# A change to a kernel

A Trainium2 kernel in Tile for eight cores. Each change is traced through the code before it is run; then its result is given, and at the end why.

## The inputs

From the reference program:

~~~python
D_MODEL = 1024
BATCH = 1
SEQ = 512
DEPTH = 2
N_GROUPS = 4
MIX_WIDTH = D_MODEL
GROUP_WIDTH = MIX_WIDTH // N_GROUPS
HEAD_DIM = 64
GROUP_HEADS = GROUP_WIDTH // HEAD_DIM
Q_BLOCK = 128
MLA_Q_LORA = 192
MLA_KV_LORA = 128
MLA_NOPE_DIM = 64
MLA_ROPE_DIM = 32
MLA_V_DIM = HEAD_DIM
ROPE_THETA = 10000.0
IDX_HEADS = 4
IDX_DIM = 32
DSA_TOPK = 256
NSA_KV_DIM = HEAD_DIM
CMP_LEN = 32
CMP_STRIDE = 16
SEL_LEN = 64
SEL_TOPN = 16
WINDOW = 512
EPS = 1e-6
NEG_INF = -1e30
kernel_name = "hymba_mla_fox_dsa_nsa_adaln"
PROJ_WIDTH = sum(w for _, w in SEGMENTS)
_drawn_inputs = setup_float32
def setup_float32(seed: int = 0) -> dict:
    key = jax.random.key(0)
    ks = jax.random.split(key, 20)
    f32 = jnp.float32
    nrm = lambda k, shape, s: jax.random.normal(k, shape, f32) * s
    D = D_MODEL
    return {
        "x": nrm(ks[0], (BATCH, SEQ, D), 1.0),
        "c": nrm(ks[1], (BATCH, D), 1.0),
        "rms_g": 1.0 + nrm(ks[2], (DEPTH, D), 0.05),
        "w_ada": nrm(ks[3], (DEPTH, D, 3 * D), 0.5 * D ** -0.5),
        "b_ada": nrm(ks[4], (DEPTH, 3 * D), 0.01),
        "w_in": nrm(ks[5], (DEPTH, D, PROJ_WIDTH), D ** -0.5),
        "mla_q_norm": 1.0 + nrm(ks[6], (DEPTH, MLA_Q_LORA), 0.05),
        "mla_w_uq": nrm(ks[7], (DEPTH, MLA_Q_LORA, GROUP_HEADS * (MLA_NOPE_DIM + MLA_ROPE_DIM)), MLA_Q_LORA ** -0.5),
        "mla_kv_norm": 1.0 + nrm(ks[8], (DEPTH, MLA_KV_LORA), 0.05),
        "mla_w_ukv": nrm(ks[9], (DEPTH, MLA_KV_LORA, GROUP_HEADS * (MLA_NOPE_DIM + MLA_V_DIM)), MLA_KV_LORA ** -0.5),
        "fox_b_f": 3.0 + nrm(ks[10], (DEPTH, GROUP_HEADS), 0.5),
        "nsa_cmp_pos": nrm(ks[11], (DEPTH, 2, CMP_LEN, NSA_KV_DIM), 0.1),
        "nsa_cmp_w1": nrm(ks[12], (DEPTH, 2, CMP_LEN * NSA_KV_DIM, NSA_KV_DIM), (CMP_LEN * NSA_KV_DIM) ** -0.5),
        "nsa_cmp_w2": nrm(ks[13], (DEPTH, 2, NSA_KV_DIM, NSA_KV_DIM), NSA_KV_DIM ** -0.5),
        "out_norm_g": 1.0 + nrm(ks[14], (DEPTH, MIX_WIDTH), 0.05),
        "w_out": nrm(ks[15], (DEPTH, MIX_WIDTH, D), MIX_WIDTH ** -0.5),
        "final_g": 1.0 + nrm(ks[16], (D,), 0.05),
    }
def setup_float32(seed=0):
    import zlib
    import numpy as np
    out = dict(_drawn_inputs(seed))
    spreads = {}
    factors = {'b_ada': 2.789,
     'mla_q_norm': 8.0,
     'mla_kv_norm': 5.253,
     'fox_b_f': 11.797,
     'nsa_cmp_pos': 4.664,
     'out_norm_g': 3.214}
    for name, (base, spread) in spreads.items():
        noise = np.random.default_rng([zlib.crc32(name.encode()), seed]).standard_normal(out[name].shape)
        drawn = base * np.exp(spread * noise) if base else spread * noise
        out[name] = __import__('jax').numpy.asarray(drawn.astype(out[name].dtype))
    for name, factor in factors.items():
        out[name] = (out[name] * factor).astype(out[name].dtype)
    return out
def setup_inputs():
    return {k: jnp.asarray(v).astype(jnp.bfloat16) for k, v in setup_float32(0).items()}
~~~

## The kernel

This version passes the check below. Parts that the changes do not touch are left out, as marked.

~~~python
import numpy as np
import concourse.bass as bass
from concourse import mybir
BF = mybir.dt.bfloat16
F32 = mybir.dt.float32
AF = mybir.ActivationFunctionType
ALU = mybir.AluOpType
AX = mybir.AxisListType.X
NEG = -1.0e30
EPS = 1e-6
R8 = [list(range(8))]
C_QLAT, C_LAT, C_KR = 0, 192, 320
C_FQ, C_FK, C_FV, C_FF = 352, 608, 864, 1120
C_DQ, C_DK, C_DV = 1124, 1380, 1636
# ... lines 15 to 17 left out
CHUNKS = [(1892, 2312), (0, 352), (2312, 2708), (608, 1124), (1380, 1892), (352, 608), (1124, 1380), (2708, 3732)]
# ... lines 19 to 21 left out
def _tables():
# ... lines 23 to 25 left out
    cb = np.zeros((128, 704), np.float32)
    cb[:, 0:128] = np.eye(128)
    lf = np.zeros((128, 2, 128), np.float32)
# ... lines 29 to 50 left out
    pcl = np.zeros((8, 4, 512), np.float32)
# ... lines 52 to 71 left out
def kernel(tc, ins, outs):
    nc = tc.nc
    cb_t, pcb_t, pcf_t, pcl_t = _tables()
    cb_d = nc.inline_tensor(cb_t, name="tab_cb")
    pcb_d = nc.inline_tensor(pcb_t, name="tab_pcb")
    pcf_d = nc.inline_tensor(pcf_t, name="tab_pcf")
    pcl_d = nc.inline_tensor(pcl_t, name="tab_pcl")
# ... lines 79 to 85 left out
class _K:
    def __init__(self, tc, nc, ins, outs, cp, wp, sb, pS, pT, pO, pM):
        self.tc, self.nc, self.ins, self.outs = tc, nc, ins, outs
        self.cp, self.wp, self.sb = cp, wp, sb
        self.pS, self.pT, self.pO, self.pM = pS, pT, pO, pM
    def S(self, shape=None, dt=F32):
        return self.pS.tile(shape or [128, 512], dt, name="psS", tag="S")
    def T(self, shape, dt=BF):
        return self.pT.tile(shape, dt, name="psT", tag="T")
    def O(self, shape, dt=F32):
        return self.pO.tile(shape, dt, name="psO", tag="O")
# ... lines 97 to 120 stand in the diff
        d["uq1"] = wp.tile([128, 384], BF, name=f"uq1_{l}")
        d["uq2"] = wp.tile([64, 384], BF, name=f"uq2_{l}")
        d["ukv"] = wp.tile([128, 512], BF, name=f"ukv_{l}")
        nc.sync.dma_start(d["uq1"][:], ins["mla_w_uq"][l, 0:128, :])
        nc.sync.dma_start(d["uq2"][:], ins["mla_w_uq"][l, 128:192, :])
        nc.sync.dma_start(d["ukv"][:], ins["mla_w_ukv"][l])
        d["c1"] = wp.tile([128, 2, 16, 64], BF, name=f"c1_{l}", tag="c1")
        d["c2"] = wp.tile([64, 2, 64], BF, name=f"c2_{l}")
        d["cpos"] = wp.tile([16, 2, 128], BF, name=f"cpos_{l}")
        return d
    def load_cmp_w(self, l):
        nc, ins, d = self.nc, self.ins, self.SW[l]
        nc.sync.dma_start(d["cpos"][:], ins["nsa_cmp_pos"][l].rearrange("a (j t) d -> j a (t d)", t=2))
        nc.sync.dma_start(d["c2"][:], ins["nsa_cmp_w2"][l].rearrange("a k n -> k a n"))
        for a in range(2):
            nc.sync.dma_start(d["c1"][:, a], ins["nsa_cmp_w1"][l, a].rearrange("(j p) n -> p j n", p=128))
# ... lines 137 to 154 stand in the diff
        nc.scalar.dma_start(vr[50:52, :], ins["mla_q_norm"][:, 0:128])
        nc.scalar.dma_start(vr[52:54, 0:64], ins["mla_q_norm"][:, 128:192])
# ... lines 157 to 190 stand in the diff
        self.pairid = cb[:, 640:704]
        self.augr_nsa, self.pcf, self.pcl = augr_nsa, pcf, pcl
        pair = cp.tile([128, 128], F32, name="pair")
        nc.vector.tensor_copy(pair[:, 0:64], self.pairid)
        nc.vector.tensor_copy(pair[:, 64:128], self.pairid)
# ... lines 196 to 203 stand in the diff
            g["idx"] = cp.tile([96, 8, 64], BF, name=f"g_idx{l}")
            g["augm"] = cp.tile([128, 512], BF, name=f"g_augm{l}")
            g["lf"] = cp.tile([4, 8, 64], F32, name=f"g_lf{l}")
            g["k1"] = cp.tile([128, 3, 8, 64], BF, name=f"g_k1{l}")
            g["cmp"] = cp.tile([128, 2, 8, 32], BF, name=f"g_cmp{l}")
            g["k2"] = cp.tile([128, 4, 8, 64], BF, name=f"g_k2{l}")
            g["v1"] = cp.tile([128, 8, 260], BF, name=f"g_v1{l}")
            g["v2"] = cp.tile([128, 8, 260], BF, name=f"g_v2{l}")
            g["mod"] = cp.tile([128, 8, 3], F32, name=f"g_mod{l}")
            nc.gpsimd.tensor_copy(g["augm"][0:64], augr_nsa[0:64, 0:512])
            G.append(g)
        self.G = G
# ... lines 216 to 221 left out
        self.qblk = cp.tile([128, 4, 128], BF, name="qblk")
        nc.gpsimd.memset(self.qblk[:], 0.0)
        self.augl_mla = cp.tile([128, 2, 128], BF, name="augl_mla")
        nc.gpsimd.tensor_copy(self.augl_mla[0:64], self.aug_al[0:64])
        self.augr_fox = cp.tile([100, 512], BF, name="augr_fox")
        nc.gpsimd.memset(self.augr_fox[:], 0.0)
        nc.gpsimd.tensor_copy(self.augr_fox[0:64], augr_nsa[0:64, 0:512])
        self.augr_dsa = cp.tile([66, 512], BF, name="augr_dsa")
        nc.gpsimd.tensor_copy(self.augr_dsa[64:66], augr_nsa[64:66, 0:512])
        self.vp = []
# ... lines 232 to 246 left out
        nc.vector.tensor_scalar(t2[:], t2[:], 1.0, None, ALU.add)
        nc.vector.reciprocal(t2[:], t2[:])
        nc.vector.tensor_tensor(t2[:], t1[:], t2[:], ALU.mult)
        sc = cp.tile([128, 8, 2], BF, name="sc")
        nc.vector.tensor_copy(sc[:, :, 0], t2[:])
        nc.vector.tensor_tensor(sc[:, :, 1], t2[:], sc[:, :, 0], ALU.subtract)
        x = cp.tile([128, 512], F32, name="x0")
        nc.vector.tensor_copy(x[:], xb[:])
# ... lines 255 to 267 stand in the diff
            self.bcast(yall[:], y[:], "R p f -> S p R f")
        for h in range(2):
            nc.sync.dma_start(self.outs[0][0, :, h * 512:(h + 1) * 512].rearrange("(r t) c -> t r c", r=8),
                              yall[h * 64:(h + 1) * 64])
    def bcast(self, dst, src, pat, acq=None):
        s = self.sems.pop(0)
        inc = self.cc.remote_dma_broadcast_einops(dst, src, remote_sem=s, repeat=pat)
        self.cc.wait_inc(s, inc, acquire=[dst if acq is None else acq])
    def mod(self, l, wada, sc):
        nc, sb = self.nc, self.sb
        ps = self.M([128, 3, 2])
        for b in range(3):
            for k in range(8):
                nc.tensor.matmul(ps[:, b], wada[:, k, b * 128:(b + 1) * 128], sc[:, k], start=(k == 0), stop=(k == 7))
        m = self.cp.tile([128, 3], F32, name=f"mod{l}")
        nc.vector.tensor_tensor(m[:], ps[:, :, 0], self.vt[:, 40 + 3 * l:43 + 3 * l], ALU.add)
        nc.vector.tensor_tensor(m[:], ps[:, :, 1], m[:], ALU.add)
        self.bcast(self.G[l]["mod"][:], m[:], "R p c -> S p R c")
    def mod_post(self, l):
        nc = self.nc
        mt = self.G[l]["mod"][:].rearrange("p r c -> p (r c)")
        a = self.cp.tile([128, 8], F32, name=f"moda{l}")
        nc.vector.scalar_tensor_tensor(a[:], mt[:, 8:16], 1.0, self.vt[:, 8 * l:8 * l + 8], ALU.add, ALU.mult)
        return a, mt[:, 0:8], mt[:, 16:24]
# ... lines 292 to 299 left out
        g = self.cp.tile([128, 512], F32, name=f"gate{l}", tag="gate")
        nc.scalar.copy(g[:], ps[:])
        return g
    def prep(self, l):
        nc, sb, d, vt = self.nc, self.sb, self.SW[l], self.vt
# ... lines 305 to 315 left out
        wc1 = self.wp.tile([128, 2, 512], BF, name=f"wc1_{l}")
        wc2 = self.wp.tile([64, 2, 512], BF, name=f"wc2_{l}")
# ... lines 318 to 322 left out
        ps = self.S()
        for h in range(4):
            nc.tensor.matmul(ps[0:64, h * 128:(h + 1) * 128], uqT[:, h, 128:192], ukT[:, h, :], start=True, stop=True)
        nc.scalar.copy(wc2[:, 0], ps[0:64])
        nc.vector.tensor_tensor(wc2[:, 1], ps[0:64], wc2[:, 0], ALU.subtract)
        wr1 = self.wp.tile([128, 4, 32], BF, name=f"wr1_{l}")
        wr2 = self.wp.tile([64, 4, 32], BF, name=f"wr2_{l}")
        for wr, uq in ((wr1, d["uq1"]), (wr2, d["uq2"])):
# ... lines 331 to 340 stand in the diff
        pT = sb.tile([128, 2, 16], BF, name="cposT", tag="cposT")
        nc.scalar.copy(pT[:], pp[:])
        ps = self.M([64, 2])
        for a in range(2):
            for j in range(16):
# ... lines 346 to 352 stand in the diff
        ss = sb.tile([128, 1], F32, name="ss", tag="ss")
        nc.scalar.activation(junk[:], x[:], AF.Square, accum_out=ss[:])
        ps = self.M([128, 1])
        nc.tensor.matmul(ps[:], self.pair[:], ss[:], start=True, stop=True)
        r = sb.tile([128, 1], F32, name="rr", tag="rr")
        nc.vector.tensor_scalar(r[:], ps[:], 1.0 / n, EPS, ALU.mult, ALU.add)
        nc.scalar.activation(r[:], r[:], AF.Ln)
        nc.scalar.activation(r[:], r[:], AF.Exp, scale=-0.5)
# ... lines 361 to 363 left out
    def projT(self, l, out, c0, n, w=None, hi=False, cut=None):
        w = self.w(l, c0, n) if w is None else w
        hs = self.hp(hi)
        for k in range(8):
            for i, h in enumerate(hs):
                self.nc.tensor.matmul(out, w[:, k, :], h[:, k, :] if cut is None else h[:].rearrange("p k (i t) -> p k t i", t=2)[:, k, cut, :],
                                      start=(k == 0 and i == 0), stop=(k == 7 and i == len(hs) - 1))
    def projTM(self, l, out, segs, hi=False):
        hs = self.hp(hi)
        for k in range(8):
            for i, h in enumerate(hs):
# ... lines 375 to 399 stand in the diff
        nc.vector.tensor_tensor(hL[:], hF[:], hT[:], ALU.subtract)
        self.hT, self.hL = hT, hL
        ps = self.M([32, 64])
        self.projT(l, ps[:], C_IK, 32, hi=True)
        ip = sb.tile([96, 64], BF, name="ip", tag="ip")
        nc.scalar.copy(ip[0:32], ps[:])
        nc.scalar.copy(ip[64:96], ps[:])
        nc.vector.tensor_tensor(ip[32:64], ps[:], ip[0:32], ALU.subtract)
# ... lines 408 to 411 left out
        iq = sb.tile([96, 256], BF, name="iq", tag="iq")
# ... lines 413 to 421 left out
        nc.vector.tensor_scalar(wcol[64:128], pgv[64:128, :, 1], 0.5, None, ALU.mult)
        gl = sb.tile([128, 6], F32, name="gl", tag="gl")
        nc.vector.tensor_scalar(gl[:], pg[:, 4:10], -40.0, None, ALU.max)
        wpm = sb.tile([128, 2, 64], F32, name="wpm", tag="wpm")
        for t in range(2):
            nc.vector.tensor_scalar(wpm[:, t, :], self.pairid, wcol[:, t:t + 1], None, ALU.mult)
        nc.scalar.activation(gl[:], gl[:], AF.Exp, scale=-1.0)
        nc.gpsimd.tensor_scalar(gl[:], gl[:], 1.0, None, ALU.add)
# ... lines 430 to 435 stand in the diff
            for i, h in enumerate(hs):
                nc.tensor.matmul(ps[0:64, 0:320], h[:, k, :], self.w(l, C_QLAT, 320)[:, k, :],
                                 start=(k == 0 and i == 0), stop=(k == 7 and i == len(hs) - 1))
        st = sb.tile([64, 2], F32, name="st", tag="st")
        jk = sb.tile([64, 192], F32, name="jk", tag="jk")
        nc.scalar.activation(jk[:, 0:128], ps[0:64, 192:320], AF.Square, accum_out=st[:, 1:2])
        nc.scalar.activation(jk[:], ps[0:64, 0:192], AF.Square, accum_out=st[:, 0:1])
        nc.vector.tensor_scalar(st[:, 0:1], st[:, 0:1], 1.0 / 192, EPS, ALU.mult, ALU.add)
# ... lines 444 to 449 left out
        pt = self.T([128, 3, 64], F32)
# ... lines 451 to 468 left out
        pv = self.S([128, 256])
# ... lines 470 to 476 left out
        pk = self.S([128, 2, 64])
# ... lines 478 to 489 left out
        self.projT(l, pr[64:96, 0, :], C_KR, 32, hi=P)
        self.projT(l, pr[64:96, 1, :], 0, 0, w=d["wkr"][:], hi=P)
        cos, sin = self.pcf[64:96, 0:64], self.pcf[64:96, 64:128]
        kt = sb.tile([96, 2, 64], F32, name="kt", tag="kt")
        nc.vector.tensor_tensor(kt[64:96, 0], pr[64:96, 0], cos, ALU.mult)
        nc.vector.tensor_tensor(kt[64:96, 1], pr[64:96, 1], sin, ALU.mult)
        kpe = sb.tile([128, 64], BF, name="kpe", tag="kpe")
        nc.vector.tensor_tensor(kt[64:96, 0], kt[64:96, 0], kt[64:96, 1], ALU.add)
# ... lines 498 to 536 stand in the diff
                self.projT(l, pq[t * 64:(t + 1) * 64, h, :], C_NQ + 64 * h, 64, hi=P)
        nq = sb.tile([128, 2, 128], BF, name="nq", tag="nq")
        nc.scalar.mul(nq[:].rearrange("p a b -> p (a b)"), pq[:].rearrange("p a b -> p (a b)"), 0.125)
        pq = self.S([128, 4, 64])
        combos = ((0, 0), (0, 1), (1, 0))
        for h in range(4):
            for i, (a_, b_) in enumerate(combos):
                hc = slice(h * 128, (h + 1) * 128)
                nc.tensor.matmul(pq[:, h, :], d["wc1"][:, a_, hc], ql1[:, b_], start=(i == 0), stop=False)
                nc.tensor.matmul(pq[:, h, :], d["wc2"][:, a_, hc], ql2[:, b_], start=False, stop=(i == 2))
        qm = sb.tile([128, 2, 256], BF, name="qm", tag="qm")
# ... lines 548 to 553 left out
        for i, (w1, w2) in enumerate(((u1, u2), (d["wr1"], d["wr2"]))):
# ... lines 555 to 558 left out
        qt = sb.tile([96, 2, 4, 64], F32, name="qt", tag="qt")
        nc.vector.tensor_tensor(qt[64:96, 0], pr[64:96, 0], cos.unsqueeze(1).broadcast_to([32, 4, 64]), ALU.mult)
        nc.vector.tensor_tensor(qt[64:96, 1], pr[64:96, 1], sin.unsqueeze(1).broadcast_to([32, 4, 64]), ALU.mult)
# ... lines 562 to 567 stand in the diff
                zc = self.w(l, C_Z, 1024)[:, k, :].rearrange("p (m c) -> p m c", m=4)[:, :, h * 128:(h + 1) * 128]
                nc.tensor.matmul(pz[h * 64:(h + 1) * 64, :], hT[:, k, :], zc, start=(k == 0), stop=(k == 7))
        zs = sb.tile([128, 512], F32, name="zs", tag="qt")
        nc.vector.tensor_scalar(zs[:], pz[:], -40.0, None, ALU.max)
        ze = sb.tile([128, 512], F32, name="ze", tag="ze")
        nc.scalar.activation(ze[:], zs[:], AF.Exp, scale=-1.0)
        nc.scalar.activation(ze[:], ze[:], AF.Ln, bias=1.0)
# ... lines 575 to 608 stand in the diff
        nc.vector.tensor_scalar(r4[:], ps[:], 1.0 / 256, EPS, ALU.mult, ALU.add)
        nc.scalar.activation(r4[:], r4[:], AF.Ln)
        nc.scalar.activation(r4[:], r4[:], AF.Exp, scale=-0.5)
        szv = sz[:].rearrange("p (m c) -> p m c", m=4)
        odt, idn = (F32, self.identf[:]) if P else (BF, self.ident)
        og = sb.tile([128, 4, 128], odt, name="og", tag="hF")
        pt = self.T([128, 4, 2, 64], odt)
# ... lines 616 to 631 left out
        po = self.S()
        for i, o in enumerate(oTs):
# ... lines 634 to 636 left out
                                     start=(k == 0 and i == 0), stop=(k == 7 and i == len(oTs) - 1))
        t = sb.tile([128, 512], F32, name="resid", tag="junk")
# ... lines 639 to 645 stand in the diff
            s = self.S()
            n = len(mms[t])
            for i, (lt, rh) in enumerate(mms[t]):
                nc.tensor.matmul(s[:], lt, rh, start=(i == 0), stop=(i == n - 1))
            nm = sb.tile([128, 1], F32, name="nm", tag="nm", bufs=4)
            nc.vector.tensor_reduce(nm[:], s[:], AX, ALU.max, negate=True)
# ... lines 652 to 664 stand in the diff
                for t in range(2):
                    sl = slice(t * 64, (t + 1) * 64)
                    v = vseg(hh) * 65
# ... lines 668 to 673 stand in the diff
        for t in range(2):
            sl = slice(t * 64, (t + 1) * 64)
# ... lines 676 to 682 stand in the diff
        for t in range(2):
# ... lines 684 to 695 stand in the diff
            pairs = G["cmp"][:, a].rearrange("p r c -> p (r c)")
            for j in range(16):
                nc.tensor.matmul(ps[:, a, :], d["c1"][:, a, j, :], pairs[:, j:j + 8 * 30 + 1:8], start=(j == 0), stop=(j == 15))
        hx = sb.tile([64, 2, 31], F32, name="hx", tag="hx")
        for a in range(2):
            nc.vector.tensor_scalar(hx[:, a], ps[:, a], d["cbias"][:, a:a + 1], -40.0, ALU.add, ALU.max)
        he = sb.tile([64, 2, 31], F32, name="he", tag="he")
        nc.scalar.activation(he[:], hx[:], AF.Exp, scale=-1.0)
        nc.scalar.activation(he[:], he[:], AF.Ln, bias=1.0)
# ... lines 705 to 710 stand in the diff
        kc = sb.tile([64, 31], BF, name="kc", tag="kc")
        nc.scalar.copy(kc[:], ps[:, 0, 0:31])
        nc.vector.tensor_copy(self.vc[:, 0:64], ps[0:31, 1, :])
        s = self.S([128, 2, 32])
        for t in range(2):
            nc.tensor.matmul(s[:, t, 0:31], nq[0:64, t, :], kc[:], start=True, stop=False)
            nc.tensor.matmul(s[:, t, 0:31], self.aug_al[0:66, t, :], self.augr_nsa[:, 512:543], start=False, stop=True)
        nm = sb.tile([128, 2], F32, name="nmc", tag="nmc")
        nc.vector.tensor_reduce(nm[:], s[:, :, 0:31], AX, ALU.max, negate=True)
# ... lines 720 to 725 stand in the diff
        ptS = sb.tile([31, 2, 128], BF, name="ptc", tag="ptc")
        nc.vector.tensor_copy(ptS[:], pt[:])
        O = [self.O([128, 2, 65]), self.O([128, 2, 65])]
# ... lines 729 to 735 stand in the diff
        nc.gpsimd.tensor_tensor(lm[:], G["lf"][:].rearrange("p r c -> p (r c)"), self.pcl[:], ALU.mult)
        cs = sb.tile([4, 512], F32, name="cs", tag="ze")
        nc.vector.tensor_tensor_scan(cs[:], lm[:], lm[:], 0.0, ALU.add, ALU.bypass)
        nc.gpsimd.tensor_scalar(lm[:], cs[:], -1.0, cs[:, 511:512], ALU.mult, ALU.add)
        hi = sb.tile([4, 512], BF, name="hi", tag="hi")
        nc.gpsimd.tensor_copy(hi[:], lm[:])
        nc.gpsimd.tensor_copy(self.augr_fox[64:68], hi[:])
        nc.gpsimd.tensor_tensor(self.augr_fox[96:100], lm[:], hi[:], ALU.subtract)
    def topk_scores(self, l, iq, wpm):
        nc, sb, G = self.nc, self.sb, self.G[l]
        rel = []
        for t in range(2):
            s = self.S()
            nc.tensor.matmul(s[:], iq[:, t * 128:(t + 1) * 128], G["idx"][:].rearrange("p r c -> p (r c)"), start=True, stop=True)
            rl = sb.tile([128, 512], F32, name="rl", tag="rl", bufs=2)
            nc.scalar.activation(rl[:], s[:], AF.Relu)
            rel.append(rl)
        s = self.S([128, 256])
        for t in range(3):
            for h in range(2):
                ks = slice(h * 256, (h + 1) * 256)
                if t < 2:
                    nc.tensor.matmul(s[h * 64:(h + 1) * 64, :], wpm[:, t, :], rel[t][:, ks], start=(t == 0), stop=False)
                else:
                    nc.tensor.matmul(s[h * 64:(h + 1) * 64, :], self.ident[0:64, 0:64], self.augr_nsa[0:64, ks], start=False, stop=True)
        sc = sb.tile([128, 256], F32, name="sc_i", tag="sc_i")
        nc.scalar.copy(sc[:], s[:])
        wk = sb.tile([128, 256], F32, name="wk", tag="wk")
# ... lines 764 to 775 stand in the diff
        bx = sb.tile([64, 129], F32, name="bx", tag="bx")
        nc.vector.tensor_copy(bx[:], top[64:128, :])
        by = sb.tile([64, 129], F32, name="by", tag="by")
        nc.vector.tensor_tensor(by[:], top[0:64, :], bx[:, ::-1], ALU.min)
# ... lines 780 to 801 left out
~~~

## The check

Each version is built for the chip and then run in the instruction-level simulator with its race detector on. The run must end, and the outputs must be finite and agree with the reference within bounds. A version can fail by a data race, a semaphore race, a deadlock, NaN or inf, wrong values, a read of memory that it has not written, or a refusal by the build. The simulator fills memory that was never written with NaN and refuses most reads of bytes that still belong to an earlier tile. Tile gives a tile its slot at its first write; tiles of one tag take their slots in the order in which the code first writes them, while other ready work may be reordered; a deadlock over slots is found when the kernel is built.

## Change 1, to the kernel above

~~~diff
--- before.py
+++ after.py
@@ -97,24 +97,31 @@
     def M(self, shape, dt=F32):
         return self.pM.tile(shape, dt, name="psM", tag="M")
     def w(self, l, c0, n):
-        for (a, b), t in zip(CHUNKS, self.W[l]):
+        for i, (a, b) in enumerate(CHUNKS):
             if a <= c0 and c0 + n <= b:
-                return t[:, :, c0 - a:c0 - a + n]
+                return self.W[l][i][:, :, c0 - a:c0 - a + n]
         raise AssertionError((c0, n))
-    def load_w(self, l):
+    def gate(self, t):
+        n = self.ngate
+        self.ngate += 1
+        if t.dtype == F32:
+            self.nc.sync.dma_start(self.gate_t[0:1, n:n + 1], t)
+        else:
+            self.nc.sync.dma_start(self.gate_b[0:1, n:n + 1], t)
+    def load_w(self, l, which):
         nc = self.nc
-        Wl = []
-        for i, (a, b) in enumerate(CHUNKS):
+        Wl = self.W.setdefault(l, {})
+        for i in which:
+            a, b = CHUNKS[i]
             n = b - a
             t = self.wp.tile([128, 8, n], BF, name=f"w{i}_{l}", tag="wzo" if i == 7 else f"w{i}", bufs=2 if i == 0 else 1)
             src = self.ins["w_in"][l, :, a:b].rearrange("(k p) n -> p k n", p=128)
             if n > 600:
-                nc.sync.dma_start(t[:, 0:4, :], src[:, 0:4, :])
-                nc.sync.dma_start(t[:, 4:8, :], src[:, 4:8, :])
+                for q in range(4):
+                    nc.sync.dma_start(t[:, 2 * q:2 * q + 2, :], src[:, 2 * q:2 * q + 2, :])
             else:
                 nc.sync.dma_start(t[:], src)
-            Wl.append(t)
-        self.W[l] = Wl
+            Wl[i] = t
     def load_small_w(self, l):
         nc, wp, ins = self.nc, self.wp, self.ins
         d = {}
@@ -137,18 +144,20 @@
     def load_wout(self, l):
         t = self.wp.tile([128, 8, 1024], BF, name=f"wout_{l}", tag="wzo")
         src = self.ins["w_out"][l].rearrange("(k p) n -> p k n", p=128)
-        self.nc.sync.dma_start(t[:, 0:4], src[:, 0:4])
-        self.nc.sync.dma_start(t[:, 4:8], src[:, 4:8])
+        for q in range(4):
+            self.nc.sync.dma_start(t[:, 2 * q:2 * q + 2], src[:, 2 * q:2 * q + 2])
         self.WO[l] = t
     def run(self, cb_d, pcb_d, pcf_d, pcl_d):
         nc, tc, ins, cp, wp, sb = self.nc, self.tc, self.ins, self.cp, self.wp, self.sb
         self.W, self.WO, self.SW = {}, {}, {}
+        wada = [wp.tile([128, 8, 384], BF, name=f"wada{l}", tag="wada") for l in range(2)]
+        nc.sync.dma_start(wada[0][:], ins["w_ada"][0].rearrange("(k p) n -> p k n", p=128))
         vr = cp.tile([64, 128], BF, name="vr")
         nc.gpsimd.memset(vr[:], 0.0)
+        cb = cp.tile([128, 704], BF, name="cb")
         nc.scalar.dma_start(vr[32:40, :], ins["c"][0].rearrange("(k p) -> k p", p=128))
+        nc.scalar.dma_start(cb[:], cb_d[:, :])
         nc.scalar.dma_start(vr[40:46, :], ins["b_ada"].rearrange("l (b p) -> (l b) p", p=128))
-        cb = cp.tile([128, 704], BF, name="cb")
-        nc.scalar.dma_start(cb[:], cb_d[:, :])
         nc.scalar.dma_start(vr[0:16, :], ins["rms_g"].rearrange("l (k p) -> (l k) p", p=128))
         nc.scalar.dma_start(vr[16:32, :], ins["out_norm_g"].rearrange("l (k p) -> (l k) p", p=128))
         nc.scalar.dma_start(vr[48:50, :], ins["mla_kv_norm"][:, :])
@@ -157,34 +166,17 @@
         xb = sb.tile([128, 512], BF, name="xb")
         for h in range(2):
             nc.sync.dma_start(xb[h * 64:(h + 1) * 64, :], ins["x"][0, :, h * 512:(h + 1) * 512])
-        wada = []
-        for l in range(2):
-            t = wp.tile([128, 8, 384], BF, name=f"wada{l}", tag="wada")
-            wada.append(t)
-        nc.sync.dma_start(wada[0][:], ins["w_ada"][0].rearrange("(k p) n -> p k n", p=128))
         pid = nc.sync.partition_id()
         augr_nsa = cp.tile([66, 544], BF, name="augr_nsa")
         nc.sync.dma_start(augr_nsa[:], pcb_d[bass.ds(pid * 66, 66), :])
         pcf = cp.tile([128, 129], F32, name="pcf")
         nc.sync.dma_start(pcf[:], pcf_d[bass.ds(pid * 128, 128), :])
         pcl = cp.tile([4, 512], F32, name="pcl")
-        nc.sync.dma_start(pcl[:], pcl_d[bass.ds(pid * 4, 4), :])
         fbT = cp.tile([4, 2], BF, name="fbT")
-        with nc.allow_non_contiguous_dma(reason="eight elements"):
-            nc.sync.dma_start(fbT[:], ins["fox_b_f"].rearrange("l h -> h l"))
         self.SW[0] = self.load_small_w(0)
-        self.load_w(0)
-        self.load_cmp_w(0)
-        nc.sync.dma_start(wada[1][:], ins["w_ada"][1].rearrange("(k p) n -> p k n", p=128))
-        self.load_wout(0)
-        fgb = cp.tile([128, 512], BF, name="fgb")
-        self.SW[1] = self.load_small_w(1)
-        self.load_w(1)
-        self.load_cmp_w(1)
-        self.load_wout(1)
-        for h in range(2):
-            nc.sync.dma_start(fgb[h * 64:(h + 1) * 64, :],
-                              ins["final_g"][h * 512:(h + 1) * 512].unsqueeze(0).broadcast_to([64, 512]))
+        self.gate_t = cp.tile([1, 64], F32, name="gate_t")
+        self.ngate = 0
+        self.load_w(0, [0, 1])
         self.ident = cb[:, 0:128]
         self.aug_fox = cb[:, 128:384].rearrange("p (t c) -> p t c", t=2)
         self.aug_al = cb[:, 384:640].rearrange("p (t c) -> p t c", t=2)
@@ -196,8 +188,7 @@
         self.pair = pair
         self.identf = cp.tile([128, 128], F32, name="identf")
         nc.vector.tensor_copy(self.identf[:], self.ident)
-        self.fbT = cp.tile([4, 2], F32, name="fbTf")
-        nc.gpsimd.tensor_copy(self.fbT[:], fbT[:])
+        self.gate_b = cp.tile([1, 64], BF, name="gate_b")
         G = []
         for l in range(2):
             g = {}
@@ -255,13 +246,43 @@
         with tc.collective(replica_groups=R8, shared_outs=shared, sems=2 * 9 + 1) as cc:
             self.cc = cc
             self.sems = list(cc.sems)
-            for l in range(2):
-                self.mod(l, wada[l], sc)
-                if l == 0:
-                    self.prep(0)
-                    x = self.layer(0, x)
-                else:
-                    x = self.layer(1, x)
+            self.mod(0, wada[0], sc)
+            self.prep(0)
+            self.gate(self.G[0]["mod"][0:1, 7, 2:3])
+            self.load_w(0, [2])
+            nc.sync.dma_start(pcl[:], pcl_d[bass.ds(pid * 4, 4), :])
+            with nc.allow_non_contiguous_dma(reason="eight elements"):
+                nc.sync.dma_start(fbT[:], ins["fox_b_f"].rearrange("l h -> h l"))
+            self.fbT = cp.tile([4, 2], F32, name="fbTf")
+            nc.gpsimd.tensor_copy(self.fbT[:], fbT[:])
+            self.gate(self.W[0][1][0:1, 7, 351:352])
+            self.load_w(0, [3])
+            self.gate(self.W[0][2][0:1, 7, 395:396])
+            self.load_w(0, [4])
+            self.gate(self.W[0][3][0:1, 7, 515:516])
+            self.load_w(0, [5, 6])
+            self.gate(self.W[0][4][0:1, 7, 511:512])
+            self.load_cmp_w(0)
+            self.SW[1] = self.load_small_w(1)
+            self.gate(self.W[0][6][0:1, 7, 255:256])
+            self.load_w(0, [7])
+            fgb = cp.tile([128, 512], BF, name="fgb")
+            for h in range(2):
+                nc.sync.dma_start(fgb[h * 64:(h + 1) * 64, :],
+                                  ins["final_g"][h * 512:(h + 1) * 512].unsqueeze(0).broadcast_to([64, 512]))
+            nc.sync.dma_start(wada[1][:], ins["w_ada"][1].rearrange("(k p) n -> p k n", p=128))
+            self.load_w(1, [0])
+            def after_k():
+                self.mod(1, wada[1], sc)
+                self.prep(1)
+            def after_z():
+                self.gate(self.G[0]["v2"][0:1, 7, 259:260])
+                self.load_wout(0)
+                self.load_w(1, [1, 2, 3, 4, 5, 6])
+                self.load_cmp_w(1)
+            x = self.layer(0, x, after_k, after_z)
+            self.load_w(1, [7])
+            x = self.layer(1, x, lambda: None, lambda: self.load_wout(1))
             r = self.rms_scale(x, 1024.0)
             y = sb.tile([128, 512], BF, name="y")
             nc.vector.scalar_tensor_tensor(y[:], x[:], r[:], fgb[:], ALU.mult, ALU.mult)
@@ -331,10 +352,9 @@
             v = uq[:].rearrange("p (h c) -> p h c", h=4)
             nc.gpsimd.tensor_scalar(wr[:, :, 0:16], v[:, :, 80:96], -1.0, None, ALU.mult)
             nc.gpsimd.tensor_copy(wr[:, :, 16:32], v[:, :, 64:80])
-        kr = self.w(l, C_KR, 32)
-        wkr = self.wp.tile([128, 8, 32], BF, name=f"wkr_{l}")
-        nc.gpsimd.tensor_scalar(wkr[:, :, 0:16], kr[:, :, 16:32], -1.0, None, ALU.mult)
-        nc.gpsimd.tensor_copy(wkr[:, :, 16:32], kr[:, :, 0:16])
+        d.update(wc1=wc1, wc2=wc2, wr1=wr1, wr2=wr2)
+    def prep_cmp(self, l):
+        nc, sb, d = self.nc, self.sb, self.SW[l]
         pp = self.T([128, 2, 16])
         for a in range(2):
             nc.tensor.transpose(pp[:, a, :], d["cpos"][:, a, :], self.ident[0:16, 0:16])
@@ -346,7 +366,7 @@
                 nc.tensor.matmul(ps[:, a:a + 1], d["c1"][:, a, j, :], pT[:, a, j:j + 1], start=(j == 0), stop=(j == 15))
         cbias = self.wp.tile([64, 2], F32, name=f"cbias_{l}")
         nc.scalar.copy(cbias[:], ps[:])
-        d.update(wc1=wc1, wc2=wc2, wr1=wr1, wr2=wr2, wkr=wkr, cbias=cbias)
+        d.update(cbias=cbias)
     def rms_scale(self, x, n):
         nc, sb = self.nc, self.sb
         junk = sb.tile([128, 512], F32, name="junk", tag="junk")
@@ -375,25 +395,27 @@
                 for g, (c0, n) in enumerate(segs):
                     self.nc.tensor.matmul(out[g * 64:(g + 1) * 64], h[:, k, :], self.w(l, c0, n)[:, k, :],
                                           start=(k == 0 and i == 0), stop=(k == 7 and i == len(hs) - 1))
-    def layer(self, l, x):
+    def layer(self, l, x, after_k, after_z):
         nc, tc, sb, cp, G = self.nc, self.tc, self.sb, self.cp, self.G[l]
         d = self.SW[l]
-        a, shift, gate = self.mod_post(l)
         r = self.rms_scale(x, 1024.0)
         P = l == 0
         xn = sb.tile([128, 512], F32, name="xn", tag="xn")
         nc.vector.tensor_scalar(xn[:], x[:], r[:], None, ALU.mult)
-        pt = self.T([128, 4, 2, 64], F32)
-        for j in range(4):
-            nc.tensor.transpose(pt[:, j].rearrange("p a b -> p (a b)"), xn[:, j * 128:(j + 1) * 128], self.identf[:])
         hF = sb.tile([128, 8, 64], F32, name="hF", tag="hF")
-        for j in range(4):
-            for h in range(2):
-                k = h * 4 + j
-                if j % 2 == 0:
-                    nc.vector.tensor_scalar(hF[:, k, :], pt[:, j, h, :], a[:, k:k + 1], shift[:, k:k + 1], ALU.mult, ALU.add)
-                else:
-                    nc.scalar.activation(hF[:, k, :], pt[:, j, h, :], AF.Identity, bias=shift[:, k:k + 1], scale=a[:, k:k + 1])
+        a, shift, gate = self.mod_post(l)
+        for g in range(2):
+            pt = self.T([128, 2, 2, 64], F32)
+            for i in range(2):
+                j = 2 * g + i
+                nc.tensor.transpose(pt[:, i].rearrange("p a b -> p (a b)"), xn[:, j * 128:(j + 1) * 128], self.identf[:])
+            for i in range(2):
+                for h in range(2):
+                    k = h * 4 + 2 * g + i
+                    if g == 0:
+                        nc.vector.tensor_scalar(hF[:, k, :], pt[:, i, h, :], a[:, k:k + 1], shift[:, k:k + 1], ALU.mult, ALU.add)
+                    else:
+                        nc.scalar.activation(hF[:, k, :], pt[:, i, h, :], AF.Identity, bias=shift[:, k:k + 1], scale=a[:, k:k + 1])
         hT = sb.tile([128, 8, 64], BF, name="hT", tag="hT")
         hL = sb.tile([128, 8, 64], BF, name="hL", tag="hL")
         nc.vector.tensor_copy(hT[:], hF[:])
@@ -430,6 +452,11 @@
         gts = sb.tile([128, 2, 3], F32, name="gts", tag="gts")
         nc.vector.reciprocal(gts[:].rearrange("p a b -> p (a b)"), gl[:])
         nc.gpsimd.tensor_scalar(gts[:, :, 0], gts[:, :, 0], self.pcf[:, 128:129], None, ALU.mult)
+        kr = self.w(l, C_KR, 32)
+        wkr = self.wp.tile([128, 8, 32], BF, name=f"wkr_{l}")
+        nc.gpsimd.tensor_scalar(wkr[:, :, 0:16], kr[:, :, 16:32], -1.0, None, ALU.mult)
+        nc.gpsimd.tensor_copy(wkr[:, :, 16:32], kr[:, :, 0:16])
+        d["wkr"] = wkr
         ps = self.S()
         hs = self.hp(P)
         for k in range(8):
@@ -498,39 +525,6 @@
         nc.vector.tensor_copy(kpe[64:96], kt[64:96, 0])
         nc.vector.tensor_tensor(kpe[96:128], kt[64:96, 0], kpe[64:96], ALU.subtract)
         self.bcast(G["augm"][64:128].rearrange("p (r c) -> p r c", r=8), kpe[64:128], "R p c -> S p R c", acq=G["augm"][64:128])
-        self.topk_scores(l, iq, wpm)
-        pk = self.S([128, 4, 64])
-        for b in range(2):
-            self.projT(l, pk[:, b, :], C_FK + 128 * b, 128, hi=P)
-        pf = self.M([4, 64])
-        self.projT(l, pf[:], C_FF, 4, hi=P)
-        for b in range(2):
-            self.projT(l, pk[:, 2 + b, :], C_DK + 128 * b, 128, hi=P)
-        kp2 = sb.tile([128, 4, 64], BF, name="kp2", tag="kp2")
-        nc.scalar.copy(kp2[:], pk[:])
-        self.bcast(G["k2"][:], kp2[:], "R p a c -> S p a R c")
-        pv = self.S([128, 256])
-        self.projTM(l, pv[:, 0:128], [(C_FV, 128), (C_FV + 128, 128)], hi=P)
-        self.projTM(l, pv[:, 128:256], [(C_DV, 128), (C_DV + 128, 128)], hi=P)
-        nc.scalar.copy(self.vp[1][:, :, 0:64], pv[:].rearrange("p (s c) -> p s c", s=4))
-        self.bcast(G["v2"][:], self.vp[1][:].rearrange("p s c -> p (s c)"), "R p f -> S p R f")
-        zf = sb.tile([4, 64], F32, name="zf", tag="zf")
-        za = sb.tile([4, 64], F32, name="za", tag="za")
-        nc.scalar.activation(zf[:], pf[:], AF.Identity, bias=self.fbT[:, l:l + 1])
-        nc.scalar.activation(za[:], zf[:], AF.Abs)
-        nc.scalar.activation(za[:], za[:], AF.Exp, scale=-1.0)
-        nc.scalar.activation(za[:], za[:], AF.Ln, bias=1.0)
-        nc.gpsimd.tensor_scalar(zf[:], zf[:], 0.0, None, ALU.min)
-        lp = sb.tile([4, 64], F32, name="lp", tag="lp")
-        nc.gpsimd.tensor_tensor(lp[:], zf[:], za[:], ALU.subtract)
-        self.bcast(G["lf"][:], lp[:], "R p c -> S p R c")
-        pq = self.S([128, 4, 64])
-        for b in range(2):
-            self.projT(l, pq[:, b, :], C_FQ + 128 * b, 128, hi=P)
-        for b in range(2):
-            self.projT(l, pq[:, 2 + b, :], C_DQ + 128 * b, 128, hi=P)
-        nc.scalar.mul(self.qblk[0:64, :, 0:64], pq[0:64], 0.125)
-        nc.vector.tensor_scalar(self.qblk[64:128, :, 64:128], pq[64:128], 0.125, None, ALU.mult)
         pq = self.S([128, 4, 64])
         for h in range(4):
             for t in range(2):
@@ -562,6 +556,69 @@
         nc.gpsimd.tensor_tensor(self.augl_mla[64:96].rearrange("p t c -> p (t c)"),
                                 qt[64:96, 0].rearrange("p h c -> p (h c)"), qt[64:96, 1].rearrange("p h c -> p (h c)"), ALU.add)
         nc.gpsimd.tensor_copy(self.augl_mla[96:128], self.augl_mla[64:96])
+        self.topk_scores(l, iq, wpm)
+        pk = self.S([128, 4, 64])
+        for b in range(2):
+            self.projT(l, pk[:, b, :], C_FK + 128 * b, 128, hi=P)
+        pf = self.M([4, 64])
+        self.projT(l, pf[:], C_FF, 4, hi=P)
+        for b in range(2):
+            self.projT(l, pk[:, 2 + b, :], C_DK + 128 * b, 128, hi=P)
+        kp2 = sb.tile([128, 4, 64], BF, name="kp2", tag="kp2")
+        nc.scalar.copy(kp2[:], pk[:])
+        self.pump(2)
+        self.bcast(G["k2"][:], kp2[:], "R p a c -> S p a R c")
+        pv = self.S([128, 256])
+        self.projTM(l, pv[:, 0:128], [(C_FV, 128), (C_FV + 128, 128)], hi=P)
+        self.projTM(l, pv[:, 128:256], [(C_DV, 128), (C_DV + 128, 128)], hi=P)
+        nc.scalar.copy(self.vp[1][:, :, 0:64], pv[:].rearrange("p (s c) -> p s c", s=4))
+        self.bcast(G["v2"][:], self.vp[1][:].rearrange("p s c -> p (s c)"), "R p f -> S p R f")
+        zf = sb.tile([4, 64], F32, name="zf", tag="zf")
+        za = sb.tile([4, 64], F32, name="za", tag="za")
+        nc.scalar.activation(zf[:], pf[:], AF.Identity, bias=self.fbT[:, l:l + 1])
+        nc.scalar.activation(za[:], zf[:], AF.Abs)
+        nc.scalar.activation(za[:], za[:], AF.Exp, scale=-1.0)
+        nc.scalar.activation(za[:], za[:], AF.Ln, bias=1.0)
+        nc.gpsimd.tensor_scalar(zf[:], zf[:], 0.0, None, ALU.min)
+        lp = sb.tile([4, 64], F32, name="lp", tag="lp")
+        nc.gpsimd.tensor_tensor(lp[:], zf[:], za[:], ALU.subtract)
+        self.bcast(G["lf"][:], lp[:], "R p c -> S p R c")
+        after_k()
+        oall = sb.tile([128, 4, 128], F32, name="oall", tag="oall")
+        self.oall = oall
+        sq = sb.tile([128, 4, 128], F32, name="junk2", tag="junk")
+        ss = sb.tile([128, 4], F32, name="ss4", tag="ss4")
+        def square(m):
+            nc.scalar.activation(sq[:, m], oall[:, m], AF.Square, accum_out=ss[:, m:m + 1])
+        def nsa(part):
+            return [[(nq[part, t, :], G["k1"][part, 1]), (self.aug_al[0:66, t, :], self.augr_nsa[:, 0:512])] for t in range(2)]
+        s_sel = self.att_a(nsa(slice(0, 64)))
+        self.pump(1)
+        pq = self.S([128, 4, 64])
+        for b in range(2):
+            self.projT(l, pq[:, b, :], C_FQ + 128 * b, 128, hi=P)
+        for b in range(2):
+            self.projT(l, pq[:, 2 + b, :], C_DQ + 128 * b, 128, hi=P)
+        nc.scalar.mul(self.qblk[0:64, :, 0:64], pq[0:64], 0.125)
+        nc.vector.tensor_scalar(self.qblk[64:128, :, 64:128], pq[64:128], 0.125, None, ALU.mult)
+        self.pump(1)
+        s_win = self.att_a(nsa(slice(64, 128)))
+        t_sel = self.att_b(s_sel)
+        self.pump(1)
+        self.prep_cmp(l)
+        cm = self.cmp_hidden(l)
+        O = self.att_c(t_sel, G["v1"], lambda h: 2)
+        self.fin_nsa(O, gts, 1, first=True)
+        self.pump(1)
+        s_mla = self.att_a([[(qm[:, 0, t * 128:(t + 1) * 128], G["k1"][:, 0]), (qm[:, 0, t * 128:(t + 1) * 128], G["k1"][:, 2]),
+                             (qm[:, 1, t * 128:(t + 1) * 128], G["k1"][:, 0]), (self.augl_mla[:, t, :], G["augm"][:])] for t in range(2)])
+        t_win = self.att_b(s_win)
+        self.pump(1)
+        cm = self.cmp_scores(l, cm, nq)
+        O = self.att_c(t_win, G["v1"], lambda h: 3)
+        self.fin_nsa(O, gts, 2)
+        self.pump(1)
+        self.fox_bias(l)
         pz = self.S()
         for k in range(8):
             for h in range(2):
@@ -575,34 +632,29 @@
         nc.scalar.activation(ze[:], ze[:], AF.Exp, scale=-1.0)
         sz = sb.tile([128, 512], F32, name="sz", tag="sz")
         nc.gpsimd.tensor_tensor(sz[:], zs[:], ze[:], ALU.mult)
+        after_z()
+        s_fox = self.att_a([[(self.qblk[:, t, :], G["k2"][:, t]), (self.aug_fox[0:100, t, :], self.augr_fox[:])] for t in range(2)])
+        t_mla = self.att_b(s_mla)
+        self.pump(1)
+        O = self.cmp_out(cm)
+        self.fin_nsa(O, gts, 0)
+        square(3)
+        self.pump(1)
+        O = self.att_c(t_mla, G["v1"], lambda h: h)
+        self.fin(O, 0)
+        square(0)
+        self.pump(16)
         gfull = self.gate_rows(l, gate)
-        oall = sb.tile([128, 4, 128], F32, name="oall", tag="oall")
-        self.oall = oall
-        self.cmp_branch(l, nq, gts)
-        O = self.attn([[(nq[0:64, t, :], G["k1"][0:64, 1]), (self.aug_al[0:66, t, :], self.augr_nsa[:, 0:512])] for t in range(2)],
-                      G["v1"], lambda h: 2)
-        self.fin_nsa(O, gts, 1)
-        O = self.attn([[(nq[64:128, t, :], G["k1"][64:128, 1]), (self.aug_al[0:66, t, :], self.augr_nsa[:, 0:512])] for t in range(2)],
-                      G["v1"], lambda h: 3)
-        self.fin_nsa(O, gts, 2)
-        O = self.attn([[(qm[:, 0, t * 128:(t + 1) * 128], G["k1"][:, 0]), (qm[:, 0, t * 128:(t + 1) * 128], G["k1"][:, 2]),
-                        (qm[:, 1, t * 128:(t + 1) * 128], G["k1"][:, 0]), (self.augl_mla[:, t, :], G["augm"][:])] for t in range(2)],
-                      G["v1"], lambda h: h)
-        self.fin(O, 0)
-        self.fox_bias(l)
-        O = self.attn([[(self.qblk[:, t, :], G["k2"][:, t]), (self.aug_fox[0:100, t, :], self.augr_fox[:])] for t in range(2)],
-                      G["v2"], lambda h: h)
+        self.topk_select(l)
+        t_fox = self.att_b(s_fox)
+        s_dsa = self.att_a([[(self.qblk[:, 2 + t, :], G["k2"][:, 2 + t]), (self.aug_al[0:66, t, :], self.augr_dsa[:])] for t in range(2)])
+        O = self.att_c(t_fox, G["v2"], lambda h: h)
         self.fin(O, 1)
-        self.topk_select(l)
-        O = self.attn([[(self.qblk[:, 2 + t, :], G["k2"][:, 2 + t]), (self.aug_al[0:66, t, :], self.augr_dsa[:])] for t in range(2)],
-                      G["v2"], lambda h: 2 + h)
+        square(1)
+        t_dsa = self.att_b(s_dsa)
+        O = self.att_c(t_dsa, G["v2"], lambda h: 2 + h)
         self.fin(O, 2)
-        if l == 0:
-            self.prep(1)
-        junk = sb.tile([128, 4, 128], F32, name="junk2", tag="junk")
-        ss = sb.tile([128, 4], F32, name="ss4", tag="ss4")
-        for m in (3, 0, 1, 2):
-            nc.scalar.activation(junk[:, m], oall[:, m], AF.Square, accum_out=ss[:, m:m + 1])
+        square(2)
         ps = self.M([128, 4])
         nc.tensor.matmul(ps[:], self.pair[:], ss[:], start=True, stop=True)
         r4 = sb.tile([128, 4], F32, name="r4", tag="r4")
@@ -639,7 +691,7 @@
         nc.vector.tensor_tensor(t[:], po[:], gfull[:], ALU.mult)
         nc.vector.tensor_tensor(x[:], t[:], x[:], ALU.add)
         return x
-    def attn(self, mms, vg, vseg):
+    def att_a(self, mms):
         nc, sb = self.nc, self.sb
         P = []
         for t in range(2):
@@ -652,13 +704,18 @@
             p = sb.tile([128, 512], BF, name="p", tag="p", bufs=4)
             nc.scalar.activation(p[:], s[:], AF.Exp, bias=nm[:])
             P.append(p)
+        return P
+    def att_b(self, P):
+        nc, sb = self.nc, self.sb
         pt = self.T([128, 8, 128])
         for t in range(2):
             for r in range(8):
                 nc.tensor.transpose(pt[t * 64:(t + 1) * 64, r, :], P[t][:, r * 64:(r + 1) * 64], self.ident)
         ptS = sb.tile([128, 8, 128], BF, name="ptS", tag="ptS", bufs=2)
-        nc.vector.tensor_copy(ptS[:, 0:4], pt[:, 0:4])
-        nc.scalar.copy(ptS[:, 4:8], pt[:, 4:8])
+        nc.scalar.copy(ptS[:], pt[:])
+        return ptS
+    def att_c(self, ptS, vg, vseg):
+        nc = self.nc
         O = [self.O([128, 2, 65]), self.O([128, 2, 65])]
         for hh in range(2):
             for r in range(8):
@@ -668,6 +725,9 @@
                     nc.tensor.matmul(O[t][sl, hh, :], ptS[sl, r, hh * 64:(hh + 1) * 64], vg[sl, r, v:v + 65],
                                      start=(r == 0), stop=(r == 7))
         return O
+    def pump(self, n):
+        for _ in range(n):
+            next(self.bg, None)
     def fin(self, O, m):
         nc, sb = self.nc, self.sb
         ri = sb.tile([128, 2, 1], F32, name="ri", tag="ri", bufs=2)
@@ -676,7 +736,7 @@
             nc.vector.reciprocal(ri[sl], O[t][sl, :, 64:65])
             nc.vector.tensor_tensor(self.oall[sl, m].rearrange("p (h c) -> p h c", h=2), O[t][sl, :, 0:64],
                                     ri[sl].broadcast_to([64, 2, 64]), ALU.mult)
-    def fin_nsa(self, O, gts, b):
+    def fin_nsa(self, O, gts, b, first=False):
         nc, sb = self.nc, self.sb
         ri = sb.tile([128, 2, 1], F32, name="ri2", tag="ri", bufs=2)
         dst = self.oall[:, 3].rearrange("p (h c) -> p h c", h=2)
@@ -684,12 +744,12 @@
             sl = slice(t * 64, (t + 1) * 64)
             nc.vector.reciprocal(ri[sl], O[t][sl, :, 64:65])
             nc.vector.tensor_tensor(ri[sl], ri[sl], gts[sl, :, b:b + 1], ALU.mult)
-            if b == 0:
+            if first:
                 nc.vector.tensor_tensor(dst[sl], O[t][sl, :, 0:64], ri[sl].broadcast_to([64, 2, 64]), ALU.mult)
             else:
                 for hh in range(2):
                     nc.vector.scalar_tensor_tensor(dst[sl, hh], O[t][sl, hh, 0:64], ri[sl, hh], dst[sl, hh], ALU.mult, ALU.add)
-    def cmp_branch(self, l, nq, gts):
+    def cmp_hidden(self, l):
         nc, sb, G, d = self.nc, self.sb, self.G[l], self.SW[l]
         ps = self.M([64, 2, 31])
         for a in range(2):
@@ -705,6 +765,9 @@
         nc.scalar.activation(he[:], he[:], AF.Exp, scale=-1.0)
         hs = sb.tile([64, 2, 31], BF, name="hs", tag="hs")
         nc.gpsimd.tensor_tensor(hs[:], hx[:], he[:], ALU.mult)
+        return hs
+    def cmp_scores(self, l, hs, nq):
+        nc, sb, G, d = self.nc, self.sb, self.G[l], self.SW[l]
         ps = self.M([64, 2, 64])
         nc.tensor.matmul(ps[:, 0, 0:31], d["c2"][:, 0, :], hs[:, 0, :], start=True, stop=True)
         nc.tensor.matmul(ps[0:31, 1, :], hs[:, 1, :], d["c2"][:, 1, :], start=True, stop=True)
@@ -720,6 +783,9 @@
         p = sb.tile([128, 2, 32], BF, name="pc", tag="pc")
         for t in range(2):
             nc.scalar.activation(p[:, t, 0:31], s[:, t, 0:31], AF.Exp, bias=nm[:, t:t + 1])
+        return p
+    def cmp_out(self, p):
+        nc, sb = self.nc, self.sb
         pt = self.T([31, 2, 128])
         for t in range(2):
             nc.tensor.transpose(pt[:, t, :], p[:, t, 0:31], self.ident)
@@ -729,7 +795,7 @@
         for t in range(2):
             for hh in range(2):
                 nc.tensor.matmul(O[t][t * 64:(t + 1) * 64, hh, :], ptS[:, t, hh * 64:(hh + 1) * 64], self.vc[:], start=True, stop=True)
-        self.fin_nsa(O, gts, 0)
+        return O
     def fox_bias(self, l):
         nc, sb, G = self.nc, self.sb, self.G[l]
         lm = sb.tile([4, 512], F32, name="lm", tag="qt")
@@ -764,12 +830,15 @@
         nc.vector.tensor_copy(wk[:], s[:])
         top = sb.tile([128, 129], F32, name="top", tag="top")
         nc.gpsimd.memset(top[:, 0:1], 3.0e38)
-        for i in range(16):
-            m8 = top[:, 1 + 8 * i:9 + 8 * i]
-            nc.vector.max(m8, wk[:])
-            if i < 15:
-                nc.vector.match_replace(wk[:], m8, wk[:], -3.0e38)
         self.sc_i, self.top = sc, top
+        def rounds():
+            for i in range(16):
+                m8 = top[:, 1 + 8 * i:9 + 8 * i]
+                nc.vector.max(m8, wk[:])
+                if i < 15:
+                    nc.vector.match_replace(wk[:], m8, wk[:], -3.0e38)
+                yield
+        self.bg = rounds()
     def topk_select(self, l):
         nc, sb = self.nc, self.sb
         sc, top = self.sc_i, self.top
~~~

### Trace

1. The diff, in order.
   - `w`, `gate`, `load_w`: `self.W[l]` becomes a dict filled by chunk number. `gate` copies one element by a sync-queue DMA into `gate_t` (F32) or `gate_b` (BF). Large loads become four pieces.
   - `load_wout`: four pieces, tag "wzo".
   - `run`: `wada` is loaded first, and `cb` moves up. `pcl`, `fbT`, `fgb` and most weight loads move inside the collective, between gates. `gate_t` and `gate_b` are new.
   - `prep` loses `wkr` (now in `layer`) and the compression bias (now `prep_cmp`).
   - `layer`: takes callbacks; the transpose uses two half-size T tiles; the nsa/mla query block precedes `topk_scores`; attention becomes `att_a`/`att_b`/`att_c` interleaved; `fox_bias` precedes z; top-k rounds become a generator driven by `pump`.
   - `fin_nsa` takes `first`; `cmp_branch` splits into three.

2. Does the dict lookup ever reach an unloaded chunk? `w` returns `self.W[l][i]` for the first chunk that contains the range. Layer 0 loads [0,1], [2], [3], [4], [5,6], [7], all before `x = self.layer(0, x, after_k, after_z)`. Layer 1 gets [0], then [1..6] in `after_z`, then [7] before `self.layer(1, ...)`. The `C_KR` read (320 to 352, chunk 1) has left `prep`, so the printed part of `prep(1)` needs no chunk of layer 1. `projT(..., 0, 0, w=d["wkr"][:])` is traced after `d["wkr"] = wkr`. Every key exists.

3. Are the gate indices in bounds? Chunk widths are 352, 396, 516, 512 and 256 for chunks 1, 2, 3, 4 and 6; the indices 351, 395, 515, 511 and 255 are each the last column. `G["mod"]` is [128, 8, 3], read at 7, 2:3. `v2` is [128, 8, 260], read at 7, 259:260. Source and destination are [1, 1] with equal dtypes, so the HWDGE cast ban in the Trainium skill's DMA page is not touched. `ngate` is 0 before the first gate. The first gate writes `gate_t`; the others write distinct columns of `gate_b`. Neither tile is read.

4. Can the sync queue block on itself? In the code its order is initial loads with w0_0 and w1_0, the `mod` gate, w2_0, `pcl`, `fbT`, the gated rest, w7_0, `fgb`, wada1 and w0_1. The `mod` gate needs every core's `mod(0)` broadcast; those need `wada[0]`, `sc`, `vr` and constants, all queued earlier. Each core runs the same program, so no core's first broadcast waits behind a gate. The weight gates wait for loads already ahead. `after_z` gates on `v2`, whose sources need chunks 3 and 4 and `vp`. No cycle.

5. Do the reused weight slots deadlock? "wzo" is first written as w7_0, wout_0, w7_1, wout_1. The last read of w7_0 is `pz`, traced before `after_z` writes wout_0. wout_0 is read at the end of layer 0, before `self.load_w(1, [7])`. In layer 1 `load_wout(1)` again follows `pz`. For tags w1 to w6 (`bufs=1`), reads are QLAT/KR, KC/VC/KS/VS/KW/VW/G, FK/FV/FF, DK/DV, FQ and DQ, all traced before `after_z`. w0 has `bufs=2`, so w0_1 may load early. wada1 is written after `mod(0)` has read wada0. c1_1 is written in `after_z`, after `prep_cmp(0)` and `cmp_hidden(0)`. Each reuse follows the old tile's last reader.

6. Are small weights in place? `load_cmp_w(0)` precedes layer 0, so `cpos`, `c1` and `c2` are written before `prep_cmp`. `SW[1]` is loaded before `after_k` runs `prep(1)`. `cbias` is set by `prep_cmp(l)` immediately before `cmp_hidden(l)`. `load_cmp_w(1)` runs before layer 1. `self.fbT` is copied after the `fbT` DMA and read in `zf`; `pcl` is loaded before `fox_bias`. `fgb` precedes its use in `y`. Any use of these names on left-out lines is not visible.

7. Semaphores: `2 * 9 + 1` is 19. Per layer the destinations are mod, idx, lf, k1, cmp, k2, v1, v2 and augm, nine; the last is `yall`. `mod(1)` now pops during layer 0, but the pop order is the same on every core and each semaphore serves one broadcast. `G[1]["mod"]` is its own tile, so an early remote arrival overwrites nothing live. Counts and destinations agree.

8. Attention slots. Tag p has `bufs=4`: s_sel and s_win fill 4; `att_b(s_sel)` releases 2; s_mla takes 2; `att_b(s_win)` releases 2; s_fox takes 2; `att_b(s_mla)`, then `att_b(s_fox)`, release before and beyond what s_dsa needs. Never above four live. Tag ptS has 2: each result is consumed by its `att_c` before the next `att_b`. `cmp_out` uses its own ptc tag. Each O pair is evacuated by `fin` or `fin_nsa` before the next pair. No slot wait points to later code.

9. Shared tags in `sb`. `lm` (qt) and `cs` (ze) finish inside `fox_bias`; `zs` (qt) and `ze` come next and end in `sz`. The order has flipped, but lifetimes do not interleave. `sq` takes "junk" from `square(3)` to `square(2)`; rms_scale's `junk` is finished, and "resid" comes after. `og` takes hF after `hT` and `hL` are made. `prep(1)` now runs with `nq`, `qm`, `gts`, `wk` and `top` live; tags on its left-out lines cannot be checked.

10. Does every top-k round run? Before `topk_select` the pumps are 2, then eight single ones, then 16: 26 calls for 16 yields. `next(self.bg, None)` tolerates the excess. `self.bg` is set in `topk_scores`, before `pump(2)`. The rounds touch only `wk` and `top`, which no interleaved printed code reuses, and `self.sc_i, self.top` stay valid. The values equal the old loop's.

11. Is the nsa sum initialised? `fin_nsa(O, gts, 1, first=True)` writes `dst` for both halves, then branches 2 and 0 accumulate. `square(3)` follows branch 0. The other squares follow their `fin`, so all four `ss` columns are written before the `pair` matmul. Closed.

12. Attention operands. `qblk` is scaled before s_fox and s_dsa; `augl_mla` before s_mla; `augr_fox` by `fox_bias` before s_fox; `topk_select` stands before s_dsa, which reads `augr_dsa`. `k2`, `v2`, `lf` and `augm` are broadcast before their readers. `vc` is written in `cmp_scores` and read in `cmp_out`. Layer 1 rewrites these persistent tiles after layer 0's tracked reads.

13. PSUM and engine rules. The half transpose tile is 2*2*64*4 = 1024 bytes; `hF` index k = 4h + 2g + i covers 0 to 7, with xn block j = 2g + i, matching the old k = 4h + j. `nc.scalar.copy(ptS[:], pt[:])` reads 8*128*2 = 2048 bytes, one bank, on ScalarE, which may read PSUM in bf16. `pf` stays in M while only S tiles are used. The SBUF growth is the two small gate tiles. Legal.

14. No fault appears in the printed lines. The riskiest new access is the gated sync queue inside the collective together with the single-slot weight reuse in `after_z`; it closes because `pz` and all projections precede `after_z()`, and `mod(0)` precedes its gate. The remaining risk lies in the tags of `prep(1)`'s left-out lines. The forecast is a pass.

Verdict before the run: it passes the check (chance of passing: 77 in 100).

### Result

The version passed the check.

## Why change 1 passed

A near version read memory that it had not written, or went out of bounds:

~~~text
concourse.bass_interp.WorkerFailure: Worker process crashed during simulation: 1 (exit code 1), 2 (exit code 1), 3 (exit code 1), 4 (exit code 1), 5 (exit code 1), 6 (exit code 1), 7 (exit code 1), 8 (exit code 1)
Worker 1 raised RuntimeError: Attempt to read data for sbuf tensor g_v20_168 (id: 34) accessed memory that's uninitialized
(The other workers' errors are in this exception's `raised`, and on stderr.)
~~~

From that version to this one:

~~~diff
--- before.py
+++ after.py
@@ -273,16 +273,15 @@
             nc.sync.dma_start(wada[1][:], ins["w_ada"][1].rearrange("(k p) n -> p k n", p=128))
             self.load_w(1, [0])
-            self.gate(self.G[0]["v2"][0:1, 7, 259:260])
-            self.load_wout(0)
-            self.load_w(1, [1, 2, 3, 4, 5, 6])
-            def mid():
+            def after_k():
                 self.mod(1, wada[1], sc)
                 self.prep(1)
-            x = self.layer(0, x, mid)
-            def late():
+            def after_z():
+                self.gate(self.G[0]["v2"][0:1, 7, 259:260])
+                self.load_wout(0)
+                self.load_w(1, [1, 2, 3, 4, 5, 6])
                 self.load_cmp_w(1)
-                self.load_w(1, [7])
-                self.load_wout(1)
-            x = self.layer(1, x, late)
+            x = self.layer(0, x, after_k, after_z)
+            self.load_w(1, [7])
+            x = self.layer(1, x, lambda: None, lambda: self.load_wout(1))
             r = self.rms_scale(x, 1024.0)
             y = sb.tile([128, 512], BF, name="y")
@@ -397,5 +396,5 @@
                     self.nc.tensor.matmul(out[g * 64:(g + 1) * 64], h[:, k, :], self.w(l, c0, n)[:, k, :],
                                           start=(k == 0 and i == 0), stop=(k == 7 and i == len(hs) - 1))
-    def layer(self, l, x, mid):
+    def layer(self, l, x, after_k, after_z):
         nc, tc, sb, cp, G = self.nc, self.tc, self.sb, self.cp, self.G[l]
         d = self.SW[l]
@@ -585,6 +584,5 @@
         nc.gpsimd.tensor_tensor(lp[:], zf[:], za[:], ALU.subtract)
         self.bcast(G["lf"][:], lp[:], "R p c -> S p R c")
-        if l == 0:
-            mid()
+        after_k()
         oall = sb.tile([128, 4, 128], F32, name="oall", tag="oall")
         self.oall = oall
@@ -622,6 +620,4 @@
         self.pump(1)
         self.fox_bias(l)
-        if l == 1:
-            mid()
         pz = self.S()
         for k in range(8):
@@ -637,4 +633,5 @@
         sz = sb.tile([128, 512], F32, name="sz", tag="sz")
         nc.gpsimd.tensor_tensor(sz[:], zs[:], ze[:], ALU.mult)
+        after_z()
         s_fox = self.att_a([[(self.qblk[:, t, :], G["k2"][:, t]), (self.aug_fox[0:100, t, :], self.augr_fox[:])] for t in range(2)])
         t_mla = self.att_b(s_mla)
~~~

The place most easily broken was the gate on `self.G[0]["v2"][0:1, 7, 259:260]`. Those bytes are filled by the peers' pushes for `self.bcast(G["v2"][:], ...)`, and only `cc.wait_inc(s, inc, acquire=[...])` ties a reader to them. That call holds no engine; it orders this core's reads that are traced after it. A read traced before it does not wait for these pushes.

Here the gate stands in `after_z`, and `layer` calls `after_z()` after `sz`, well past the `v2` broadcast. The gate's DMA therefore waits for the count.

In the near version the same gate line stood in `run` before `x = self.layer(0, x, mid)`, so before the broadcast and its `wait_inc` were traced. The DMA read a tile not yet filled, and the message names it: `sbuf tensor g_v20_168` "accessed memory that's uninitialized". Moving the gate into `after_z`, with the two loads behind it, is what differs for that read. The other remote gate, on `G[0]["mod"]`, follows `self.mod(0, wada[0], sc)`, which broadcasts and acquires that tile first.

The deciding rule, that later accesses of an acquired buffer wait and earlier ones do not, comes from the tools' settled facts.

On a chip. No chip run of this version is shown, and a pass in the simulator leaves that open.

The trace in hindsight. The forecast was right, but no step tests the gate's read of `v2` against its `wait_inc` as a question of trace order. Step 12 says that `v2` is broadcast before its readers, but under the attention operands and without the gate. Step 4 names the gate: "`after_z` gates on `v2`, whose sources need chunks 3 and 4 and `vp`", asked only as a deadlock; step 14 cites slot reuse and `mod(0)`.

Step 8 holds: each O pair is evacuated by `fin` or `fin_nsa` before the next pair, and its slot counts recount. Step 10's 26 calls recount: 2, eight ones, 16.

Step 9 left `prep(1)`'s unprinted tags open; the pass settles them for the simulator. Steps 6 and 9 rested on left-out lines.

To carry over. When a change adds or moves a local read of a buffer that peers fill by broadcast, check that the read is traced after the `wait_inc` whose `acquire` names that buffer.
